# A change to a kernel

A Trainium2 kernel in raw Bass. Each change is traced through the code before it is run; then its result is given, and at the end why.

## The inputs

From the reference program:

~~~python
D_MODEL = 1024
BATCH = 1
SEQ = 1024
DEPTH = 1
MIX_WIDTH = D_MODEL
DA_HEADS = 4
DA_QK_DIM = 64
DA_V_DIM = 2 * DA_QK_DIM
DA_WIDTH = DA_HEADS * DA_V_DIM
Q_BLOCK = 128
ML_HEADS = 4
ML_QK_DIM = 64
ML_V_DIM = 128
ML_WIDTH = ML_HEADS * ML_V_DIM
ML_CONV = 4
ML_CHUNK = 64
FORGET_BIAS_LO = 3.0
FORGET_BIAS_HI = 6.0
REL_BUCKETS = 32
REL_MAX_DIST = 128
N_EXPERTS = 32
TOP_K = 4
D_FF = D_MODEL
SWIGLU_LIMIT = 7.0
SWIGLU_ALPHA = 1.702
MOE_BLOCK = 128
NORM_EPS = 1e-5
DA_Q_COLS = DA_HEADS * 2 * DA_QK_DIM
DA_K_COLS = DA_HEADS * 2 * DA_QK_DIM
DA_V_COLS = DA_WIDTH
ML_Q_COLS = ML_HEADS * ML_QK_DIM
ML_K_COLS = ML_HEADS * ML_QK_DIM
ML_V_COLS = ML_WIDTH
ML_O_COLS = ML_WIDTH
ML_GATE_COLS = 2 * ML_HEADS
IN_COLS = DA_Q_COLS + DA_K_COLS + DA_V_COLS + ML_Q_COLS + ML_K_COLS + ML_V_COLS + ML_O_COLS + ML_GATE_COLS
kernel_name = "hymba_diffattn_mlstm_moe_block"
_drawn_inputs = setup_inputs
def setup_inputs(seed: int = 0) -> dict:
    key = jax.random.key(seed)
    ks = jax.random.split(key, 24)
    def nrm(k, shape, s):
        return s * jax.random.normal(k, shape, jnp.float32)
    forget_b = jnp.linspace(FORGET_BIAS_LO, FORGET_BIAS_HI, ML_HEADS, dtype=jnp.float32)[None] + nrm(ks[10], (DEPTH, ML_HEADS), 0.1)
    input_b = nrm(ks[11], (DEPTH, ML_HEADS), 0.1)
    return {
        "x": jax.random.normal(ks[0], (BATCH, SEQ, D_MODEL), jnp.float32),
        "norm_attn_g": 1.0 + nrm(ks[1], (DEPTH, D_MODEL), 0.02),
        "w_in": nrm(ks[2], (DEPTH, D_MODEL, IN_COLS), D_MODEL ** -0.5),
        "rel_bias_table": nrm(ks[3], (REL_BUCKETS, DA_HEADS), 0.5),
        "lambda_q1": nrm(ks[4], (DEPTH, DA_QK_DIM), 0.1),
        "lambda_k1": nrm(ks[5], (DEPTH, DA_QK_DIM), 0.1),
        "lambda_q2": nrm(ks[6], (DEPTH, DA_QK_DIM), 0.1),
        "lambda_k2": nrm(ks[7], (DEPTH, DA_QK_DIM), 0.1),
        "diff_norm_g": 1.0 + nrm(ks[8], (DEPTH, DA_WIDTH), 0.02),
        "mlstm_conv_w": nrm(ks[9], (DEPTH, ML_CONV, ML_Q_COLS + ML_K_COLS), 0.5),
        "mlstm_conv_b": nrm(ks[12], (DEPTH, ML_Q_COLS + ML_K_COLS), 0.02),
        "mlstm_gate_b": jnp.concatenate([input_b, forget_b], axis=-1),
        "mlstm_o_b": nrm(ks[13], (DEPTH, ML_WIDTH), 0.1),
        "mlstm_norm_g": 1.0 + nrm(ks[14], (DEPTH, ML_WIDTH), 0.02),
        "w_out": nrm(ks[15], (DEPTH, MIX_WIDTH, D_MODEL), MIX_WIDTH ** -0.5),
        "norm_ffn_g": 1.0 + nrm(ks[16], (DEPTH, D_MODEL), 0.02),
        "router_w": nrm(ks[17], (DEPTH, D_MODEL, N_EXPERTS), D_MODEL ** -0.5),
        "router_b": nrm(ks[18], (DEPTH, N_EXPERTS), 0.01),
        "expert_w_gu": nrm(ks[19], (DEPTH, N_EXPERTS, D_MODEL, 2 * D_FF), D_MODEL ** -0.5),
        "expert_b_gu": nrm(ks[20], (DEPTH, N_EXPERTS, 2 * D_FF), 0.01),
        "expert_w_down": nrm(ks[21], (DEPTH, N_EXPERTS, D_FF, D_MODEL), D_FF ** -0.5),
        "expert_b_down": nrm(ks[22], (DEPTH, N_EXPERTS, D_MODEL), 0.01),
        "final_norm_g": 1.0 + nrm(ks[23], (D_MODEL,), 0.02),
    }
def setup_inputs(seed=0):
    import zlib
    import numpy as np
    out = dict(_drawn_inputs(seed))
    spreads = {}
    factors = {'expert_b_gu': 8.0, 'expert_b_down': 8.0, 'final_norm_g': 2.91}
    for name, (base, spread) in spreads.items():
        noise = np.random.default_rng([zlib.crc32(name.encode()), seed]).standard_normal(out[name].shape)
        drawn = base * np.exp(spread * noise) if base else spread * noise
        out[name] = __import__('jax').numpy.asarray(drawn.astype(out[name].dtype))
    for name, factor in factors.items():
        out[name] = (out[name] * factor).astype(out[name].dtype)
    return out
~~~

## The kernel

This version passes the check below. Parts that the changes do not touch are left out, as marked.

~~~python
import math
from contextlib import ExitStack
import numpy as np
import concourse.bass as bass
from concourse import mybir
F32 = mybir.dt.float32
I32 = mybir.dt.int32
U32 = mybir.dt.uint32
ALU = mybir.AluOpType
ACT = mybir.ActivationFunctionType
AX = mybir.AxisListType.X
P = 128
SEQ = 1024
D = 1024
NT = SEQ // P
# ... lines 16 to 18 left out
MLH = 4
# ... lines 20 to 25 left out
NF = D_FF // P
# ... lines 27 to 52 left out
def build(nc, x, norm_attn_g, w_in, rel_bias_table, lambda_q1, lambda_k1, lambda_q2, lambda_k2,
# ... lines 54 to 67 left out
    with ExitStack() as ctx:
# ... lines 69 to 72 left out
        PS = ctx.enter_context(nc.psum_tensor("PS", [P, 8, HALF], F32))
        def bank(b):
            return PS[:, b, :]
# ... lines 76 to 91 left out
        ml_raw = kn(unit10[:, :], 4)
        ml_qk = kn(pairB[:, 0:4096], 4)
# ... lines 94 to 97 left out
        row_a, row_b, row_c = (pairB[0:MLH, 5120 + 1024 * i:6144 + 1024 * i] for i in range(3))
        row_g = pairB[0:MLH, 4096:5120]
        ml_v = unit[0][:, 0:NT * MLH * (DV + 1)].rearrange("p (t h d) -> p t h d", t=NT, h=MLH)
        o_gate = kn(unit11[:, :], 4)
        m_wide = kn(unit[4][:, :], MLH)
        ml_e = kn(unit10[:, 0:1024], 2)
        ml_w = kn(unit10[:, 1024:2048], 2)
        ml_hr = kn(unit10[:, 2048:2560], MLH)
        ml_sq = kn(unit10[:, 2560:3072], MLH)
# ... lines 107 to 109 left out
        ml_fade = kn(scratch[:, 520:520 + MLH * (2 * NT - 3)], 2 * NT - 3)
# ... lines 111 to 115 left out
        prob.append([u[:, 3072:4096] for u in (unit[4], unit10)])
# ... lines 117 to 148 left out
        ident, ones, before = sb("ident", [P, P]), sb("ones", [P, P]), sb("before", [P, P])
# ... lines 150 to 155 left out
        lam = sb("lam", [P, 4])
        a_col, em_col = sb("a_col", [P, NT, MLH]), sb("em_col", [P, NT, MLH])
# ... lines 158 to 181 left out
        (small_in, consts, vec_ps, vec_ready, strip_ps, strip_row_ready, strip_out, strip_in, mean_sq,
         rstd_ready, x_scaled, x_turned, hT_ready, proj_done, proj_evac, conv_done, sig_done, qk_done,
         log_f_part, em_in, em_ready, cols_ps, cols_ready, wide_ps, wide_ready,
         dve_step, act_step, pool_step) = (sem(n) for n in (
             "small_in", "consts", "vec_ps", "vec_ready", "strip_ps", "strip_row_ready", "strip_out",
             "strip_in", "mean_sq", "rstd_ready", "x_scaled", "x_turned", "hT_ready", "proj_done",
             "proj_evac", "conv_done", "sig_done", "qk_done", "log_f_part", "em_in", "em_ready",
             "cols_ps", "cols_ready", "wide_ps", "wide_ready", "dve_step", "act_step",
             "pool_step"))
        (ml_s_done, ml_e_ready, ml_x_ready, ml_w_ready, ml_fade_in, ml_fade_ready, ml_k_ready,
         ml_u_done, ml_c_ready, ml_qd_ready, ml_q_ready, ml_h_done) = (sem(n) for n in (
             "ml_s_done", "ml_e_ready", "ml_x_ready", "ml_w_ready", "ml_fade_in", "ml_fade_ready",
             "ml_k_ready", "ml_u_done", "ml_c_ready", "ml_qd_ready", "ml_q_ready", "ml_h_done"))
        (ml_norm_ready, ml_turned,
         ml_mixed, da_logits, da_max, da_exp, da_a_ready, da_aT_ps, da_aT_ready, da_o_done, da_o_read,
         da_norm_ready, da_turned, da_mixed, w_out_in0, w_out_in1) = (sem(n) for n in (
             "ml_norm_ready", "ml_turned", "ml_mixed", "da_logits", "da_max", "da_exp", "da_a_ready",
             "da_aT_ps", "da_aT_ready", "da_o_done", "da_o_read", "da_norm_ready", "da_turned", "da_mixed",
# ... lines 200 to 202 left out
        (out_proj_done, x1_ready, h2_ready, h2_turned, h2T_ready, logits_done, top_ready, gate_exp,
         chosen_ready, pos_ps, place_read, where_ready, list_clear, list_out, list_in, b_turned, b_ready,
         b_down_in, items_ready, row_ids, acc_in, g_out, g_read, g_ready) = (sem(n) for n in (
             "out_proj_done", "x1_ready", "h2_ready", "h2_turned", "h2T_ready", "logits_done", "top_ready",
             "gate_exp", "chosen_ready", "pos_ps", "place_read", "where_ready", "list_clear", "list_out",
             "list_in", "b_turned", "b_ready", "b_down_in", "items_ready", "row_ids", "acc_in", "g_out",
# ... lines 209 to 217 left out
        lam_ready, lam_exp, item_iotas, b_gu_in, v_ones, yT_clear = (sem(n) for n in (
            "lam_ready", "lam_exp", "item_iotas", "b_gu_in", "v_ones", "yT_clear"))
# ... lines 220 to 232 left out
            return ap.unsqueeze(1).broadcast_to([ap.shape[0], n, ap.shape[1]])
        QKM, Q, K, V, MV, MO, GATE = range(7)
        outs = [(QKM, h, m) for h in range(2) for m in range(4)] + [(GATE, 0, 0)]
        outs += [(MV, 0, t) for t in range(NT)]
        for g in (MO, Q, K):
            outs += [(g, h, m) for h in range(2) for m in range(4)]
        outs += [(V, 0, t) for t in range(NT)]
        N_OUTS = len(outs)
        after_group = {g: 1 + max(o for o, (k, _, _) in enumerate(outs) if k == g) for g in range(7)}
# ... lines 242 to 252 stand in the diff
        def by_parity(ap, n):
            return ap.rearrange("p (g b n) -> p b g n", b=2, n=n)
        da_units = [(t, h) for t in range(NT) for h in range(DAH)]
        da_groups = []
        for t, h in da_units:
            da_groups.append([list(range(j, min(j + 4, t + 1))) for j in range(0, t + 1, 4)])
        N_UNITS = len(da_units)
# ... lines 260 to 266 stand in the diff
        def _(sp):
            first_col = [1536, 0, 512, 1024, 2048, 2560]
            def load_group(g):
                c = first_col[g]
                sp.dma_start(group_w[g], w_in_k[:, :, c:c + HALF]).then_inc(group_in[g], 16)
            for t in range(4):
                sp.dma_start(x_raw[:, t, :], x_rows[t]).then_inc(rows_in[t], 16)
            load_group(QKM)
            for t in range(4, NT):
                sp.dma_start(x_raw[:, t, :], x_rows[t]).then_inc(rows_in[t], 16)
            sp.wait_ge(consts, 1)
            for lo, c in ((0, 3072), (32, 3076)):
                sp.dma_start(gate_w[:, :, lo:lo + 4], w_in_k[:, :, c:c + 4]).then_inc(gate_w_in, 16)
            for g in (MV, MO, Q, K, V):
                load_group(g)
            for n, v in enumerate((lambda_q1, lambda_k1, lambda_q2, lambda_k2)):
# ... lines 283 to 291 left out
            sp.wait_ge(proj_done, after_group[K])
            sp.dma_start(strip, strip_wide.rearrange("h p n -> p h n")).then_inc(strip_in, 16)
            sp.wait_ge(proj_done, after_group[V])
# ... lines 295 to 356 left out
        def _(pool):
            step = Steps(pool, pool_step)
            pool.memset(gate_bias[:, :], 0.0).then_inc(gate_bias_clear, 1)
            step.do(pool.memset(ident[:, :], 0.0))
            pool.affine_select(out=ident[:, :], in_=ident[:, :], compare_op=ALU.not_equal, fill=1.0, base=0,
                               pattern=[[-1, P]], channel_multiplier=1).then_inc(ident_ready, 1)
            pool.memset(gate_w, 0.0).then_inc(consts, 1)
            pool.memset(neg_half[:, :], -0.5).then_inc(consts, 1)
            pool.memset(ones[:, :], 1.0).then_inc(consts, 1)
            step.do(pool.memset(pick, 0.0))
            pool.affine_select(out=pick, in_=pick, compare_op=ALU.not_equal, fill=1.0, base=0,
                               pattern=[[-1, 4], [0, P]], channel_multiplier=1).then_inc(consts, 1)
            pool.memset(strip_row[:, SEQ:STRIP + 1], MASKED).then_inc(strip_row_ready, 1)
            step.do(pool.memset(before[:, :], 1.0))
            pool.affine_select(out=before[:, :], in_=before[:, :], compare_op=ALU.is_gt, fill=0.0, base=0,
                               pattern=[[1, P]], channel_multiplier=-1).then_inc(consts, 1)
# ... lines 373 to 383 left out
            pool.affine_select(out=above, in_=above, compare_op=ALU.is_ge, fill=1e4, base=0,
                               pattern=[[1, P]], channel_multiplier=-1).then_inc(consts, 1)
# ... lines 386 to 469 left out
        def _(pe):
            pe.wait_ge(ident_ready, 1)
            def turn_x(t):
                pe.wait_ge(x_scaled, t + 1)
                if t >= 2:
                    pe.wait_ge(hT_ready, t - 1)
                for k in range(KD):
                    ins = pe.transpose(bank(4 + 2 * (t % 2) + k // 4)[:, P * (k % 4):P * (k % 4) + P],
                                       x_raw[:, t, P * k:P * k + P], ident[:, :])
                ins.then_inc(x_turned, 1)
            def project(o):
                kind, a, b = outs[o]
                ps_bank = bank(out_bank[o])
                if kind < 6:
                    pe.wait_ge(group_in[kind], 16)
                if kind in (QKM, Q, K, MO):
                    pe.wait_ge(hT_ready, 4 * a + 4)
                if 4 <= o < first_shared:
                    pe.wait_ge(proj_evac, o - 3)
                elif o == 0:
                    pe.wait_ge(vec_ready, 1)
                if kind == GATE:
                    pe.wait_ge(gate_w_in, 32)
                    pe.wait_ge(hT_ready, NT)
                for k in range(KD):
                    if kind in (V, MV):
                        ps, lhs, rhs = ps_bank, hT[:, k, P * b:P * b + P], group_w[kind][:, k, :]
                    elif kind == GATE:
                        pe.matmul(ps_bank[0:36, :], gate_w[:, k, :], hT[:, k, 0:HALF], start=(k == 0), stop=(k == KD - 1))
                        ps, lhs, rhs = ps_bank[64:100, :], gate_w[:, k, :], hT[:, k, HALF:SEQ]
                    else:
                        ps, lhs = ps_bank, group_w[kind][:, k, P * b:P * b + P]
                        rhs = hT[:, k, HALF * a:HALF * a + HALF]
                    ins = pe.matmul(ps, lhs, rhs, start=(k == 0), stop=(k == KD - 1))
                ins.then_inc(proj_done, 1)
            turn_x(0)
            pe.wait_ge(gain_rows_in, 16)
            pe.transpose(bank(0)[:, 0:KD], vec_rows[V_GA:V_GA + KD, :], ident[0:KD, 0:KD]).then_inc(vec_ps, 1)
            for t in range(1, 4):
# ... lines 509 to 516 stand in the diff
            pe.wait_ge(table_in, 32)
            for half in range(2):
                pe.matmul(bank(6 + half)[0:DAH, :], table[:, :], one_hot[:, HALF * half:HALF * half + HALF],
# ... lines 520 to 541 stand in the diff
                    pe.wait_ge(ml_mixed, shared[j - 2][1] + 1)
            def ml_scores(t):
                if t:
                    pe.wait_ge(ml_w_ready, t)
                    pe.wait_ge(ml_k_ready, t)
                for h in range(MLH):
                    lo = 64 * (h % 2)
                    ins = pe.matmul(bank(h % 2)[:, P * (h // 2):P * (h // 2) + P], ml_qk[lo:lo + 64, 2 + h // 2, P * t:P * t + P],
                                    ml_qk[lo:lo + 64, h // 2, P * t:P * t + P], start=True, stop=True)
                if t < NT - 1:
                    for b in range(2):
                        ins = pe.transpose(bank(b)[:, 2 * P:3 * P], ml_qk[:, 2 + b, P * t:P * t + P], ident[:, :])
                ins.then_inc(ml_s_done, 1)
# ... lines 555 to 562 left out
            def ml_sums(t):
# ... lines 564 to 568 left out
                for h in range(MLH):
                    c, lo = (DV + 1) * (h // 2), 64 * (h % 2)
                    ins = pe.matmul(bank(2 + h % 2)[:, c:c + DV + 1], ml_w[:, t % 2, P * h:P * h + P],
                                    ml_v[:, t, h, :], start=True, stop=(t == 0))
                    if t:
                        ins = pe.matmul(bank(2 + h % 2)[:, c:c + DV + 1],
                                        ml_qs[lo:lo + 64, t % 2, P * (h // 2):P * (h // 2) + P],
                                        ml_state[lo:lo + 64, t % 2, h // 2, :], start=False, stop=True)
                ins.then_inc(ml_h_done, 1)
            def ml_turn(t, ps):
                pe.wait_ge(ml_norm_ready, t + 1)
# ... lines 580 to 592 stand in the diff
                    project(n)
                    if t < NT - 1:
                        ml_chunk_state(t)
                elif what == "turn":
                    share(j)
                    ml_turn(n, bank(turn_bank[n]))
                else:
                    if step_out == 1 and t + 1 < NT:
                        ml_scores(t + 1)
                    share(j)
                    project(n)
            def da_logit(u):
                t, h = da_units[u]
# ... lines 606 to 612 stand in the diff
                    w = P * min(4, t + 1 - c)
                    for m in range(2):
                        ins = pe.matmul(bank(2 * m + c // 4)[:, 0:w], da_q[64 * m:64 * m + 64, h, P * t:P * t + P],
                                        da_k[64 * m:64 * m + 64, h, P * c:P * c + w], start=True, stop=True)
                ins.then_inc(da_logits, 1)
            def next_bank(what, n):
                banks = RING if u < N_UNITS + 2 else END_RING
                if len(ring) >= len(banks):
                    before_it, m = ring[-len(banks)]
                    pe.wait_ge(ring_read[before_it], m + 1)
                ring_bank[what, n] = banks[len(ring) % len(banks)]
                ring.append((what, n))
                return bank(ring_bank[what, n])
            da_first = [sum(len(x) for x in da_groups[:u]) for u in range(len(da_units))]
            def da_turn_weights(u, n):
# ... lines 628 to 631 left out
                for i, j in enumerate(da_groups[u][n]):
                    ins = pe.transpose(bank(4)[:, P * i:P * i + P], prob[u % 3][0][:, P * j:P * j + P], ident[:, :])
                ins.then_inc(da_aT_ps, 1)
            def da_values(u):
# ... lines 636 to 638 left out
                for n, js in enumerate(da_groups[u]):
                    g = da_first[u] + n
                    pe.wait_ge(da_aT_ready, g + 1)
                    for i, j in enumerate(js):
# ... lines 643 to 645 left out
            def da_turn(t):
                pe.wait_ge(da_norm_ready, t + 1)
                ps = next_bank("mix", t)
                for h in range(DAH):
                    ins = pe.transpose(ps[:, P * h:P * h + P], da_o[:, h, :], ident[:, :])
                ins.then_inc(da_turned, 1)
            def turn_biases(n):
                pe.wait_ge((b_gu_in, b_down_in)[n], 16)
                ps = next_bank("bias", n)
                rows = (b_gu_rows, b_down_rows)[n]
                for f in range((2 * NF, KD)[n]):
                    ins = pe.transpose(ps[:, 32 * f:32 * f + 32], rows[:, P * f:P * f + P], ident[0:N_EXP, 0:N_EXP])
                ins.then_inc(b_turned, 1)
            def out_project(t, half):
                if t == 0 and half == 0:
                    pe.wait_ge(w_out_in0, 16)
                    pe.wait_ge(w_out_in1, 16)
                    pe.wait_ge(ml_mixed, NT)
                pe.wait_ge(da_mixed, t + 1)
                ps = next_bank("half", 2 * t + half)
                for k in range(KD):
                    ins = pe.matmul(ps, (da_mixT, ml_mixT)[k // 4][:, k % 4, P * t:P * t + P],
                                    w_o[k // 4][:, k % 4, HALF * half:HALF * half + HALF],
                                    start=(k == 0), stop=(k == KD - 1))
                ins.then_inc(out_proj_done, 1)
            def turn_x1(t, kb):
                pe.wait_ge(x1_ready, 2 * t + kb + 1)
                ps = next_bank("h2", 2 * t + kb)
                for k in range(4):
                    ins = pe.transpose(ps[:, P * k:P * k + P], x1[:, t % 3, HALF * kb + P * k:HALF * kb + P * k + P],
                                       ident[:, :])
                ins.then_inc(h2_turned, 1)
            def route(t):
# ... lines 679 to 681 left out
                ps = next_bank("logits", t)
                for k in range(KD):
                    ins = pe.matmul(ps[:, 0:N_EXP], h2T[t % 2][:, k, :], rw[:, k, :], start=(k == 0), stop=(k == KD - 1))
                ins.then_inc(logits_done, 1)
            def place(t):
                pe.wait_ge(chosen_ready, t + 1)
                ps = next_bank("place", t)
                ins = pe.matmul(ps[:, 0:N_EXP], before[:, :], mask[:, t % 4, :], start=True, stop=(t == 0))
                if t:
                    ins = pe.matmul(ps[:, 0:N_EXP], ones[:, :], mask_sum[:, t % 4, :], start=False, stop=True)
                if t == NT - 1:
# ... lines 693 to 700 stand in the diff
                if u == 2:
# ... lines 702 to 711 stand in the diff
                        place(t - 1)
                if u % 4 == 1 and 0 <= t < NT - 2:
                    out_project(t, 1)
                if u % 4 == 2 and t >= 0:
                    turn_x1(t, 0)
                    turn_x1(t, 1)
                if u % 4 == 3 and t >= -1:
                    if t >= 0:
                        route(t)
# ... lines 721 to 737 left out
            def turn_rows(i, blocks=2):
                pe.wait_ge(xg_in, 32 * i + 32)
                for q in range(4):
                    for k in range(2):
                        for b in range(blocks):
                            ins = pe.transpose(bank(4 + q)[:, 256 * k + P * b:256 * k + P * b + P],
                                               xg[:, b, P * (2 * q + k):P * (2 * q + k) + P], ident[:, :])
# ... lines 745 to 754 left out
            def turn_y(blocks=2):
                for q in range(2 * blocks):
                    for m in range(4):
                        ins = pe.transpose(bank(4 + q)[:, P * m:P * m + P],
                                           yT[:, 4 * (q % 2) + m, P * (q // 2):P * (q // 2) + P], ident[:, :])
# ... lines 760 to 763 left out
            pe.wait_ge(b_ready, 2)
# ... lines 765 to 767 left out
            n_last, n_next, landed, drained, first_six, all_eight, half = (pe.alloc_register(n) for n in (
                "n_last", "n_next", "landed", "drained", "first_six", "all_eight", "half"))
            pe.load(n_next, item_n[0:1, 0:1])
            pe.reg_mov(n_last, SEQ)
            for reg, value in ((landed, 16), (drained, 1), (first_six, 4), (all_eight, 4), (half, 0)):
# ... lines 773 to 775 left out
            with pe.Fori(0, ITEMS // GROUP + 1) as g:
                with pe.If(GROUP * g < last):
                    with pe.Fori(0, GROUP):
                        i = pe.snap(item, min_val=0, max_val=ITEMS - 1)
                        with pe.If(i < last):
# ... lines 781 to 783 left out
                            with pe.Fori(0, 3) as p:
                                block0 = pe.snap(half, min_val=0, max_val=KD * ITEM)
# ... lines 786 to 806 left out
                                with pe.Else():
                                    with pe.If(p < 2):
# ... lines 809 to 815 left out
                                        pe.reg_mov(half, KD * ITEM)
                                    with pe.Else():
                                        pe.reg_add(first_six, first_six, 5)
                                        pe.reg_mov(half, 0)
# ... lines 820 to 828 left out
        def _(act):
# ... lines 830 to 840 left out
            for ap, row, n in ((norm_ffn_g, V_GF, 8), (diff_norm_g, V_GD, 4),
                               (mlstm_norm_g, V_GM, 4), (mlstm_conv_b, V_CB, 4), (mlstm_o_b, V_OB, 4)):
                act.dma_start(vec_rows[row:row + n, :], ap.rearrange("l (k p) -> (l k) p", p=P)).then_inc(small_in, 16)
# ... lines 844 to 853 left out
            def take_strip():
                for half in range(2):
                    act.wait_ge(strip_ps, half + 1)
                    act.activation(strip_row[:, HALF * half:HALF * half + HALF], bank(6 + half)[0:DAH, :],
                                   ACT.Copy).then_inc(strip_row_ready, 1)
            def take_out(o):
                kind, a, b = outs[o]
                ps = bank(out_bank[o])
                act.wait_ge(proj_done, o + 1)
                if o == 0:
                    act.wait_ge(squared, NT)
                cols = slice(HALF * a, HALF * a + HALF)
                if kind == QKM:
                    ins = act.activation(ml_raw[:, b, cols], ps, ACT.Copy)
                elif kind == GATE:
                    act.activation(gate_rows[0:36, 0:HALF], ps[0:36, :], ACT.Identity, bias=gate_bias[0:36, :])
                    ins = act.activation(gate_rows[0:36, HALF:SEQ], ps[64:100, :], ACT.Identity, bias=gate_bias[64:100, :])
                elif kind == Q:
                    ins = act.activation(da_q[:, b, cols], ps, ACT.Copy, scale=DQ ** -0.5)
                elif kind == K:
                    if (a, b) == (0, 0):
                        act.wait_ge(cols_ready, 2)
                        act.wait_ge(wide_ready, 8)
                    ins = act.activation(da_k[:, b, cols], ps, ACT.Copy)
                elif kind == V:
                    ins = act.activation(da_v[:, b, :], ps, ACT.Copy)
                elif kind == MV:
                    ins = act.activation(ml_v[:, b, :, 0:DV], kn(ps, MLH), ACT.Copy)
                else:
                    if (a, b) == (0, 0):
                        act.wait_ge(vec_ready, 2)
                        act.wait_ge(strip_out, 16)
                    ins = act.activation(o_gate[:, b, cols], ps, ACT.Sigmoid, bias=vec[:, V_OB + b:V_OB + b + 1])
                ins.then_inc(proj_evac, 1)
            for o in range(after_group[MV]):
                take_out(o)
                if o == 3:
                    take_strip()
                if o + 1 == after_group[GATE]:
                    act.wait_ge(proj_evac, o + 1)
                    step.do(act.activation(row_a, gate_rows[32:36, :], ACT.Abs))
                    step.do(act.activation(row_a, row_a, ACT.Exp, scale=-1.0))
# ... lines 896 to 911 stand in the diff
                    act.activation(ml_sq[:, h, :], ml_hr[:, h, :], ACT.Square,
                                   accum_out=small[:, h:h + 1]).then_inc(ml_squared, 1)
            def ml_exp(t):
                act.wait_ge(ml_e_ready, t + 1)
                act.activation(ml_e[:, t % 2, :], ml_e[:, t % 2, :], ACT.Exp, scale=-1.0).then_inc(ml_x_ready, 1)
            def ml_fade_q(t):
                if t >= 2:
                    act.wait_ge(ml_h_done, t - 1)
                for h in range(MLH):
                    lo = 64 * (h % 2)
                    ins = act.activation(ml_qs[lo:lo + 64, t % 2, P * (h // 2):P * (h // 2) + P],
# ... lines 923 to 942 stand in the diff
                for m in range(2):
                    act.wait_ge(da_max, 2 * u + m + 1)
                    p = prob[u % 3][m][:, 0:w]
                    act.activation(p, p, ACT.Exp, bias=small[:, 8 + 4 * (u % 2) + m:9 + 4 * (u % 2) + m],
                                   accum_out=small[:, 10 + 4 * (u % 2) + m:11 + 4 * (u % 2) + m]).then_inc(da_exp, 1)
            def square_x1(t):
                act.wait_ge(x1_ready, 2 * t + 2)
                if t:
                    act.wait_ge(x1_squared, t)
                act.activation(x1_sq, x1[:, t % 3, :], ACT.Square, accum_out=ssq[:, t:t + 1]).then_inc(x1_squared, 1)
            def exp_logits(t):
# ... lines 954 to 956 left out
                act.activation(exp_lg[:, :], lg[:, :], ACT.Exp, bias=small[:, 16:17]).then_inc(gate_exp, 1)
            g = 0
            for u in range(len(da_units) + 2):
                for js in (da_groups[u - 2] if u >= 2 else ()):
                    act.wait_ge(da_aT_ps, g + 1)
                    w = P * len(js)
                    act.activation(probT[:, g % 2, 0:w], bank(4)[:, 0:w], ACT.Copy).then_inc(da_aT_ready, 1)
                    g += 1
                if u % 4 == 2 and u >= 10:
                    square_x1((u - 10) // 4)
                if u % 4 == 1 and u >= 13:
                    exp_logits((u - 13) // 4)
                if u < len(da_units):
# ... lines 970 to 975 stand in the diff
                    if t:
                        act.wait_ge(da_turned, t)
                    act.activation(da_o, kn(bank(6), DAH), ACT.Copy).then_inc(da_o_read, 1)
                    act.wait_ge(da_o_read, t + 1)
                    for h in range(DAH):
                        act.activation(da_sq[:, h, :], da_o[:, h, :], ACT.Square,
                                       accum_out=small[:, h:h + 1]).then_inc(da_squared, 1)
            square_x1(NT - 2)
# ... lines 984 to 1000 left out
            with act.Fori(0, ITEMS // GROUP + 1) as g:
                with act.If(GROUP * g < last):
                    with act.Fori(0, GROUP):
                        i = act.snap(item, min_val=0, max_val=ITEMS - 1)
                        with act.If(i < last):
                            act.wait_ge(cur_b_ready, i + 1)
                            for c in range(4):
                                gate_slot, up_slot = 2 * (c % 2), 2 * (c % 2) + 1
                                act.wait_ge(bank_read[gate_slot], 3 * i + c // 2 + 2)
                                act.activation(glu_s[:, c % 2, :], glu_t[:, c % 2, :], ACT.Sigmoid,
                                               scale=ALPHA).then_inc(sig_ready, 1)
                                act.wait_ge(slab_done[up_slot], 3 * i + c // 2 + 1)
                                for j in range(2):
                                    ins = act.activation(lin_b[:, c % 2, ITEM * j:ITEM * j + ITEM],
                                                         bank(up_slot)[:, ITEM * j:ITEM * j + ITEM], ACT.Identity,
                                                         bias=cur_b[:, NF + 2 * c + j:NF + 2 * c + j + 1])
# ... lines 1017 to 1019 left out
                            for s in range(SLOTS):
                                act.wait_ge(slab_done[s], 3 * i + 3)
                                for j in range(2):
                                    ins = act.activation(yT[:, 2 * s + j, :], bank(s)[:, ITEM * j:ITEM * j + ITEM], ACT.Identity,
                                                         bias=cur_b[:, 2 * NF + 2 * s + j:2 * NF + 2 * s + j + 1])
# ... lines 1025 to 1034 left out
        def _(dve):
# ... lines 1036 to 1064 left out
            for n in range(2):
                step.do(dve.tensor_tensor_reduce(lam_in[:, 2 * n, :], lam_in[:, 2 * n, :], lam_in[:, 2 * n + 1, :], 1.0, 0.0,
                                                 ALU.mult, ALU.add, lam[:, n:n + 1]))
            dve.tensor_scalar(gd_scaled[:, :], vec[:, V_GD:V_GD + 4], 1.0 - LAM_INIT, None,
                              ALU.mult).then_inc(lam_ready, 1)
            dve.wait_ge(log_f_part, 1)
            step.do(dve.tensor_scalar(row_b, gate_rows[32:36, :], 0.0, None, ALU.min))
            step.do(dve.tensor_tensor(row_b, row_b, row_a, ALU.subtract))
# ... lines 1073 to 1079 left out
            running(row_b, row_a, ALU.add)
            step.do(dve.tensor_tensor(row_c, row_g, row_b, ALU.subtract))
            step.do(dve.tensor_scalar(row_a, row_c, 0.0, None, ALU.max))
            running(row_a, row_g, ALU.max)
            dve.tensor_tensor(row_b, row_b, row_a, ALU.add).then_inc(em_in, 1)
            dve.wait_ge(proj_evac, after_group[GATE])
            for m in range(4):
                def tap(n):
                    return vec[:, V_CW + 4 * n + m:V_CW + 4 * n + m + 1]
                step.do(dve.tensor_scalar(ml_qk[:, m, :], ml_raw[:, m, :], tap(3), vec[:, V_CB + m:V_CB + m + 1],
                                          ALU.mult, ALU.add))
                for s in range(1, 4):
                    ins = dve.scalar_tensor_tensor(out=ml_qk[:, m, s:], in0=ml_raw[:, m, :SEQ - s], scalar=tap(3 - s),
                                                   in1=ml_qk[:, m, s:], op0=ALU.mult, op1=ALU.add)
                    if s < 3:
                        step.do(ins)
                    else:
                        ins.then_inc(conv_done, 1)
            for m in range(4):
                dve.wait_ge(sig_done, m + 1)
                dve.scalar_tensor_tensor(out=ml_qk[:, m, :], in0=ml_qk[:, m, :], scalar=1.0 if m < 2 else DQ ** -0.5,
                                         in1=ml_raw[:, m, :], op0=ALU.mult, op1=ALU.mult).then_inc(qk_done, 1)
            dve.wait_ge(cols_ps, 1)
            dve.tensor_copy(a_col[:, :, :], kn(bank(4)[:, 0:32])).then_inc(cols_ready, 1)
            dve.tensor_copy(em_col[:, :, :], kn(bank(4)[:, 32:64])).then_inc(cols_ready, 1)
            dve.wait_ge(proj_evac, after_group[MV])
            dve.memset(ml_v[:, :, :, DV:DV + 1], 1.0).then_inc(v_ones, 1)
            def head_mean_square(squared_heads, tiles):
                dve.wait_ge(squared_heads, MLH * tiles)
# ... lines 1109 to 1127 left out
            def ml_mix(t, ps):
                dve.wait_ge(ml_turned, t + 1)
                dve.tensor_tensor(ml_mixT[:, :, P * t:P * t + P], kn(ps, 4), o_gate[:, :, P * t:P * t + P],
                                  ALU.mult).then_inc(ml_mixed, 1)
            def ml_diag(t):
                if t >= 2:
                    dve.wait_ge(ml_w_ready, t - 1)
                for h in range(MLH):
# ... lines 1136 to 1145 left out
            def ml_queries(t):
                dve.wait_ge(ml_qd_ready, t)
                qs = kn(ml_qs[:, t % 2, :], 2)
                dve.tensor_tensor(qs, qs, ml_qk[:, 0:2, P * t:P * t + P], ALU.mult).then_inc(ml_q_ready, 1)
            def ml_keys(t):
                if t >= 2:
                    dve.wait_ge(ml_u_done, t - 1)
                dve.tensor_tensor(ml_kt[:, t % 2, :].rearrange("p (b h d) -> p b h d", b=2, h=2),
                                  PS[:, 0:2, 2 * P:3 * P].rearrange("p b (h d) -> p b h d", h=2),
                                  wide(ml_fade[:, t, :].rearrange("p (b h) -> p b h", b=2), 64),
                                  ALU.mult).then_inc(ml_k_ready, 1)
            def ml_carry(t):
# ... lines 1158 to 1161 left out
                for h in range(MLH):
# ... lines 1163 to 1167 left out
                    else:
                        ins = dve.scalar_tensor_tensor(out=new, in0=old, scalar=ml_fade[lo:lo + 64, NT - 2 + t, h:h + 1],
                                                       in1=add, op0=ALU.mult, op1=ALU.add)
                ins.then_inc(ml_c_ready, 1)
            dve.wait_ge(wide_ready, 8)
            dve.wait_ge(cols_ready, 2)
            ends = m_wide[:, :, P - 1:SEQ - P:P].rearrange("p h t -> p t h")
            dve.tensor_tensor(ml_fade[:, 0:NT - 1, :], a_col[:, 0:NT - 1, :], ends, ALU.subtract)
            dve.tensor_tensor(ml_fade[:, NT - 1:, :], ends[:, 0:NT - 2, :], ends[:, 1:NT - 1, :],
                              ALU.subtract).then_inc(ml_fade_in, 1)
            dve.wait_ge(consts, 6)
            ml_diag(0)
            ml_diag(1)
            dve.wait_ge(ml_fade_ready, 1)
            for t in range(NT):
# ... lines 1183 to 1194 left out
                if t == 0:
                    dve.wait_ge(proj_evac, after_group[MO])
# ... lines 1197 to 1199 left out
            dve.wait_ge(lam_exp, 1)
            step.do(dve.tensor_tensor(lam[:, 0:1], lam[:, 3:4], lam[:, 2:3], ALU.subtract))
            step.do(dve.tensor_scalar(lam[:, 1:2], lam[:, 0:1], -LAM_INIT, None, ALU.add))
# ... lines 1203 to 1217 left out
            def da_combine(u):
# ... lines 1219 to 1225 left out
                step.do(dve.tensor_tensor(small[:, 22:23], small[:, 21:22], lam[:, 1:2], ALU.mult))
# ... lines 1227 to 1235 left out
            def da_mix(t):
                dve.wait_ge(da_turned, t + 1)
                dve.tensor_tensor(da_mixT[:, :, P * t:P * t + P], kn(bank(ring_bank["mix", t]), 4), wide(gd_scaled[:, :], P),
                                  ALU.mult).then_inc(da_mixed, 1)
            def take_biases(n):
                dve.wait_ge(b_turned, n + 1)
                lo, hi = ((0, 2 * NF), (2 * NF, 2 * NF + KD))[n]
                dve.tensor_copy(b_all[:, :, lo:hi].rearrange("p e f -> p f e"),
                                bank(ring_bank["bias", n])[:, 0:N_EXP * (hi - lo)].rearrange("p (f e) -> p f e", e=N_EXP)) \
                   .then_inc(b_ready, 1)
            def residual(t, half):
                dve.wait_ge(out_proj_done, 2 * t + half + 1)
                dve.wait_ge(x_again_in[t % 3], 16 * (t // 3 + 1))
                cols = slice(HALF * half, HALF * half + HALF)
                dve.tensor_tensor(x1[:, t % 3, cols], bank(ring_bank["half", 2 * t + half]), x1[:, t % 3, cols],
                                  ALU.add).then_inc(x1_ready, 1)
# ... lines 1252 to 1254 left out
            def scale_rows(t):
                dve.wait_ge(x1_ready, 2 * t + 2)
# ... lines 1257 to 1260 left out
            def take_h2T(t):
                for kb in range(2):
                    dve.wait_ge(h2_turned, 2 * t + kb + 1)
                    dve.tensor_tensor(h2T[t % 2][:, 4 * kb:4 * kb + 4, :], kn(bank(ring_bank["h2", 2 * t + kb]), 4),
                                      wide(vec[:, V_GF + 4 * kb:V_GF + 4 * kb + 4], P), ALU.mult).then_inc(h2T_ready, 1)
            def choose(t):
# ... lines 1267 to 1273 left out
                dve.scalar_tensor_tensor(out=lg[:, :], in0=bank(ring_bank["logits", t])[:, 0:N_EXP], scalar=rstd[:, t:t + 1],
# ... lines 1275 to 1296 left out
            def slots(t):
                dve.wait_ge(pos_ps, t + 1)
                ps = bank(ring_bank["place", t])
# ... lines 1300 to 1310 left out
                                         op0=ALU.mult, op1=ALU.add).then_inc(where_ready, 1)
            da_softmax_in(0)
            da_combine(0)
            da_softmax_in(1)
            ml_mean(NT - 1)
            da_combine(1)
            ml_norm(NT - 1)
            ml_mix(NT - 1, bank(ring_bank["ml", NT - 1]))
# ... lines 1319 to 1326 stand in the diff
                        choose(t - 1)
                if u % 4 == 1 and t >= 0:
                    residual(t, 0)
                    if t >= 1:
                        scale_rows(t - 1)
                        slots(t - 1)
                if u % 4 == 2 and t >= 0:
                    residual(t, 1)
# ... lines 1335 to 1478 left out
def kernel(**inputs):
# ... lines 1480 to 1483 left out
    for name, a in [(n, inputs[n]) for n in _INS] + [("buckets", bucket_rows())]:
        a = np.ascontiguousarray(a)
        arrays[f"in_{name}_dram"] = a
        args.append(nc.dram_tensor(f"in_{name}_dram", a.shape, mybir.dt.from_np(a.dtype), kind="ExternalInput").ap())
    args.append(nc.dram_tensor("out_0_dram", (1, SEQ, D), F32, kind="ExternalOutput").ap())
# ... lines 1489 to 1491 left out
~~~

## The check

Each version is built for the chip and then run in the instruction-level simulator with its race detector on. The run must end, and the outputs must be finite and agree with the reference within bounds. A version can fail by a data race, a semaphore race, a deadlock, NaN or inf, wrong values, a read of memory that it has not written, or a refusal by the build. The simulator fills memory that was never written with NaN and refuses most reads of bytes that still belong to an earlier tile.

## Change 1, to the kernel above

~~~diff
--- before.py
+++ after.py
@@ -242,11 +242,15 @@
         def ml_num():
             return PS[:, 2:4, 0:2 * (DV + 1)].rearrange("p b (g d) -> p b g d", g=2)
         first_shared = after_group[MO]
-        shared = []
+        LATE_V = 4
+        shared, chunk_outs = [], []
         for t in range(NT):
-            o = first_shared + 3 * t
-            shared += [("out", o)] + ([("turn", t - 1)] if t else []) + [("out", o + 1), ("out", o + 2)]
+            o = first_shared + (3 * t if t < 4 else 2 * t + 4)
+            chunk_outs.append(range(o, o + (3 if t < 4 else 2)))
+            shared += [("out", o)] + ([("turn", t - 1)] if t else []) + [("out", n) for n in chunk_outs[t][1:]]
+        step_of = {n: (t, k) for t, ns in enumerate(chunk_outs) for k, n in enumerate(ns)}
         out_bank = {o: o % 4 for o in range(first_shared)}
+        out_bank.update({first_shared - 2: 6, first_shared - 1: 7})
         out_bank.update({n: 6 + j % 2 for j, (what, n) in enumerate(shared) if what == "out"})
         turn_bank = {n: 6 + j % 2 for j, (what, n) in enumerate(shared) if what == "turn"}
         turn_bank[NT - 1] = 7
@@ -260,7 +264,7 @@
         N_SMALL = 6 + 4
         RING, END_RING = (5, 7), (0, 1, 2, 3)
         ring, ring_bank = [], {}
-        ring_read = {"ml": ml_mixed, "bias": b_ready, "mix": da_mixed, "half": x1_ready,
+        ring_read = {"v": proj_evac, "ml": ml_mixed, "bias": b_ready, "mix": da_mixed, "half": x1_ready,
                      "h2": h2T_ready, "logits": logits_read, "place": place_read}
         block = ctx.enter_context(nc.Block())
         @block.sync
@@ -509,8 +513,10 @@
                 turn_x(t)
             for o in range(4):
                 project(o)
-            for t in range(4, NT):
-                turn_x(t)
+                if o < 3:
+                    turn_x(4 + o)
+                if o == 2:
+                    turn_x(NT - 1)
             pe.wait_ge(hT_ready, NT)
             pe.wait_ge(small_in, 16 * N_SMALL)
             pe.transpose(bank(5)[:, 0:V_ROWS], vec_rows, ident[0:V_ROWS, 0:V_ROWS]).then_inc(vec_ps, 1)
@@ -520,22 +526,22 @@
                           start=True, stop=True).then_inc(strip_ps, 1)
             for o in range(4, after_group[MV]):
                 project(o)
-            pe.wait_ge(em_ready, 1)
-            pe.wait_ge(consts, 5)
-            for n, row in enumerate((row_c, row_b)):
-                for t in range(NT):
-                    ins = pe.transpose(bank(4)[:, 32 * n + 4 * t:32 * n + 4 * t + 4], row[:, P * t:P * t + P],
-                                       ident[0:MLH, 0:MLH])
-            ins.then_inc(cols_ps, 1)
-            for n, o in enumerate(range(after_group[MV], after_group[MO])):
+            def turn_gate_rows():
+                pe.wait_ge(em_ready, 1)
+                pe.wait_ge(consts, 5)
+                for n, row in enumerate((row_c, row_b)):
+                    for t in range(NT):
+                        ins = pe.transpose(bank(4)[:, 32 * n + 4 * t:32 * n + 4 * t + 4], row[:, P * t:P * t + P],
+                                           ident[0:MLH, 0:MLH])
+                ins.then_inc(cols_ps, 1)
+            def widen(n):
                 if n >= 2:
                     pe.wait_ge(wide_ready, n - 1)
                 pe.matmul(bank(6 + n % 2), pick[0:MLH, n // 2, :], row_a[:, HALF * (n % 2):HALF * (n % 2) + HALF],
                           start=True, stop=True).then_inc(wide_ps, 1)
-                project(o)
             def share(j):
                 if j < 2:
-                    pe.wait_ge(wide_ready, 7 + j)
+                    pe.wait_ge(proj_evac, first_shared - 1 + j)
                 elif shared[j - 2][0] == "out":
                     pe.wait_ge(proj_evac, shared[j - 2][1] + 1)
                 else:
@@ -580,13 +586,23 @@
                 for h in range(MLH):
                     ins = pe.transpose(ps[:, P * h:P * h + P], ml_hr[:, h, :], ident[:, :])
                 ins.then_inc(ml_turned, 1)
-            pe.wait_ge(qk_done, 4)
-            pe.wait_ge(proj_evac, first_shared)
+            for n, o in enumerate(range(after_group[MV], after_group[MO])):
+                if n >= 6:
+                    pe.wait_ge(wide_ready, n + 1)
+                project(o)
+                if n == 0:
+                    turn_gate_rows()
+                if n < 4:
+                    widen(2 * n)
+                    widen(2 * n + 1)
+                if n == 6:
+                    pe.wait_ge(qk_done, 4)
+                    pe.wait_ge(proj_evac, first_shared - 4)
+                    ml_scores(0)
+            pe.wait_ge(proj_evac, first_shared - 2)
             pe.wait_ge(v_ones, 1)
-            ml_scores(0)
             for j, (what, n) in enumerate(shared):
-                t = (n - first_shared) // 3 if what == "out" else n + 1
-                step_out = n - first_shared - 3 * t
+                t, step_out = step_of[n] if what == "out" else (n + 1, None)
                 if what == "out" and step_out == 0:
                     ml_sums(t)
                     share(j)
@@ -606,7 +622,7 @@
                 if u == 0:
                     pe.wait_ge(ml_divided, NT)
                     pe.wait_ge(ml_mixed, NT - 1)
-                    pe.wait_ge(proj_evac, N_OUTS)
+                    pe.wait_ge(proj_evac, N_OUTS - LATE_V)
                 if u:
                     pe.wait_ge(da_max, 2 * u)
                 for c in range(0, t + 1, 4):
@@ -693,8 +709,16 @@
                     pe.matmul(ps[:, N_EXP:2 * N_EXP], ones[:, :], mask_sum[:, t % 4, :], start=True, stop=False)
                     ins = pe.matmul(ps[:, N_EXP:2 * N_EXP], ones[:, :], mask[:, t % 4, :], start=False, stop=True)
                 ins.then_inc(pos_ps, 1)
+            def late_values(u):
+                o = N_OUTS - LATE_V + u
+                next_bank("v", o)
+                out_bank[o] = ring_bank["v", o]
+                project(o)
+            u = 0
             da_logit(0)
+            late_values(0)
             da_logit(1)
+            late_values(1)
             for u in range(2, N_UNITS + 2):
                 t = u // 4 - 2
                 da_turn_weights(u - 2, 0)
@@ -702,10 +726,12 @@
                     ml_turn(NT - 1, next_bank("ml", NT - 1))
                 if u < N_UNITS:
                     da_logit(u)
+                if u < LATE_V:
+                    late_values(u)
                 if len(da_groups[u - 2]) > 1:
                     da_turn_weights(u - 2, 1)
-                if u in (4, 6):
-                    turn_biases(u // 2 - 2)
+                if u in (5, 7):
+                    turn_biases((u - 5) // 2)
                 if u % 4 == 0 and t >= 0:
                     out_project(t, 0)
                     if t >= 1:
@@ -896,16 +922,10 @@
                     act.activation(row_a, row_a, ACT.Ln, bias=ones[0:MLH, 0:1]).then_inc(log_f_part, 1)
             act.wait_ge(em_in, 1)
             act.activation(row_b, row_b, ACT.Exp, scale=-1.0).then_inc(em_ready, 1)
-            for n, o in enumerate(range(after_group[MV], after_group[MO])):
+            def take_wide(n):
                 act.wait_ge(wide_ps, n + 1)
                 act.activation(m_wide[:, n // 2, HALF * (n % 2):HALF * (n % 2) + HALF], bank(6 + n % 2),
                                ACT.Copy).then_inc(wide_ready, 1)
-                take_out(o)
-                if n >= 4:
-                    act.wait_ge(conv_done, n - 3)
-                    act.activation(ml_raw[:, n - 4, :], ml_qk[:, n - 4, :], ACT.Sigmoid).then_inc(sig_done, 1)
-            act.wait_ge(lam_ready, 1)
-            act.activation(lam[:, 2:4], lam[:, 0:2], ACT.Exp).then_inc(lam_exp, 1)
             def ml_square(t):
                 act.wait_ge(ml_divided, t + 1)
                 for h in range(MLH):
@@ -923,20 +943,29 @@
                                          m_wide[lo:lo + 64, h, P * t:P * t + P], ACT.Exp,
                                          bias=m_wide[lo:lo + 64, h, P * t - 1:P * t], scale=-1.0)
                 ins.then_inc(ml_qd_ready, 1)
-            act.wait_ge(ml_fade_in, 1)
-            act.activation(ml_fade[:, :, :], ml_fade[:, :, :], ACT.Exp).then_inc(ml_fade_ready, 1)
-            ml_exp(0)
-            ml_exp(1)
+            for n, o in enumerate(range(after_group[MV], after_group[MO])):
+                if n == 7:
+                    act.wait_ge(lam_ready, 1)
+                    act.activation(lam[:, 2:4], lam[:, 0:2], ACT.Exp).then_inc(lam_exp, 1)
+                    act.wait_ge(ml_fade_in, 1)
+                    act.activation(ml_fade[:, :, :], ml_fade[:, :, :], ACT.Exp).then_inc(ml_fade_ready, 1)
+                    ml_exp(0)
+                    ml_exp(1)
+                take_out(o)
+                if n < 4:
+                    take_wide(2 * n)
+                    take_wide(2 * n + 1)
+                    act.wait_ge(conv_done, n + 1)
+                    act.activation(ml_raw[:, n, :], ml_qk[:, n, :], ACT.Sigmoid).then_inc(sig_done, 1)
             for t in range(NT):
                 if t + 1 < NT:
                     ml_fade_q(t + 1)
                 if t + 2 < NT:
                     ml_exp(t + 2)
-                take_out(first_shared + 3 * t)
-                if t < NT - 1:
-                    ml_square(t)
-                take_out(first_shared + 3 * t + 1)
-                take_out(first_shared + 3 * t + 2)
+                for n in chunk_outs[t]:
+                    take_out(n)
+                    if n == chunk_outs[t][0] and t < NT - 1:
+                        ml_square(t)
             def da_exps(u):
                 t, h = da_units[u]
                 w = P * (t + 1)
@@ -970,6 +999,8 @@
                     da_exps(u)
                 if u == 0:
                     ml_square(NT - 1)
+                if u < LATE_V:
+                    take_out(N_OUTS - LATE_V + u)
                 if u % DAH == 1 and u > DAH:
                     t = u // DAH - 1
                     act.wait_ge(da_o_done, DAH * t + DAH)
@@ -1319,8 +1350,8 @@
             da_softmax_in(2)
             for u in range(3, N_UNITS + 1):
                 t = u // 4 - 2
-                if u in (5, 7):
-                    take_biases(u // 2 - 2)
+                if u in (6, 8):
+                    take_biases((u - 6) // 2)
                 if u % 4 == 0 and t >= 0:
                     da_mix(t)
                     if t >= 1:
~~~

### Trace

1. Hunks in order.
- 242: `chunk_outs`, `step_of`; `out_bank` sends outs 23 and 24 to banks 6 and 7; four V outs leave `shared`.
- 260: `ring_read` gains "v" → `proj_evac`.
- 509: `turn_x(4..7)` is woven between `project(0..3)`; banks 4-7.
- 520: the gate-row turns and widening become functions; `share` waits on `proj_evac` for j < 2.
- 580: MO projections carry the turns, `widen` and, at n == 6, `ml_scores(0)`; new wait values.
- 606, 693, 702: `late_values` for four outs through ring banks 5 and 7; bias turns move to u = 5, 7.
- 896, 923: the ACT queue is reordered to match (`take_wide`, sigmoid, `ml_exp`).
- 970: ACT takes late outs at u < 4.
- 1319: DVE takes biases at u = 6, 8.

2. Numbering. QKM is 0-7, GATE 8, MV 9-16, MO 17-24, Q 25-32, K 33-40, V 41-48; `N_OUTS` = 49, `first_shared` = 25. For t = 0..3 the chunks are 25-27, 28-30, 31-33, 34-36; for t = 4..7, `o = 25 + 2t + 4` gives 37-38, 39-40, 41-42, 43-44. The late outs are 45-48, V tiles 4-7. Every out appears exactly once.

3. Does weaving the x turns stall? `turn_x(4)` waits `hT_ready` ≥ 3 and `turn_x(7)` waits ≥ 6; the projections use banks 0-3, the turns 4-7. `project(0)` waits `hT_ready` ≥ 4 and `vec_ready` ≥ 1. `take_out(0)` waits `squared` NT, but `project(1..3)` need no evacuation, since their wait begins at o = 4. No cycle appears among the printed lines.

4. Banks of the MO outs: 17→1, 18→2, 19→3, 20→0, 21→1, 22→2, 23→6, 24→7. `project(o)` waits `proj_evac` ≥ o−3, so 21 waits for 18 outs (0-17), which clears out 17 from bank 1, and 22 clears out 18 from bank 2. For 23, `pe.wait_ge(wide_ready, n + 1)` with n = 6 is 7, meaning widen(6) has been read from bank 6; for 24 it is 8, covering widen(7) in bank 7. Those two are closed. Inside `widen`, n ≥ 2 waits `wide_ready` ≥ n−1, so each predecessor two back has been read. The strip in banks 6 and 7 is read on ACT after `take_out(3)`, before outs that `project(17)` already requires by `proj_evac` ≥ 14.

5. `ml_scores(0)` runs after `project(23)` is issued. It writes `bank(h % 2)`, banks 0 and 1, columns 0:256 for the scores and 256:384 for the key transposes. Which outs still occupy those banks? Out 20 in bank 0 and out 21 in bank 1. Each evacuation is one `ins.then_inc(proj_evac, 1)` in out order on ACT, so out o is certainly read only when `proj_evac` ≥ o+1: 21 for out 20, 22 for out 21.
The waits are `pe.wait_ge(qk_done, 4)` and `pe.wait_ge(proj_evac, first_shared - 4)`, which is 21. That covers out 20 and leaves out 21 uncovered.

6. Can another wait supply the missing order? ACT's loop runs n = 0: out 17, wides, sigmoid 0; up to n = 3: out 20, wides 6 and 7, sigmoid 3; then n = 4: `take_out(21)`. `qk_done` 4 comes from DVE after `sig_done` 4, raised at n = 3, ahead of `take_out(21)` on ACT. `wide_ready` 7 or 8 is also raised at n = 3. `project(22)` needs `proj_evac` 19 and `project(23)` needs 20. The DVE chain before `qk_done` waits on `proj_evac` only at `after_group[GATE]` = 9. `t` is 0, so the `ml_w_ready` and `ml_k_ready` waits are skipped. Nothing printed orders ACT's read of out 21 before PE's write.

7. Is the overlap real? `take_out(21)` is `act.activation(o_gate[:, b, cols], ps, ACT.Sigmoid, ...)` over all 512 columns of bank 1, 128 partitions. `ml_scores(0)` with h = 1 writes columns 0:128 of the same bank, h = 3 columns 128:256, and the b = 1 transpose 256:384. These are the same bytes and bank. The Trainium skill's PSUM page says a TensorE write and a ScalarE read of one bank and quadrant together are not arbitrated and raise a collision error, so a semaphore must separate them. Whether the two meet in time depends on speed: ACT may be through out 21 while DVE finishes its last product. Ordering by duration is still not ordering by semaphore. This is an unordered write after read.

8. `ml_sums(0)` next: banks 2 and 3. The wait `proj_evac` ≥ `first_shared - 2` = 23 covers out 22 in bank 2, and out 19 in bank 3. This one closes. It stands after `ml_scores(0)`, so it cannot protect bank 1. `share(0)` and `share(1)` wait 24 and 25, which clear outs 23 and 24 from banks 6 and 7.

9. ACT at n == 7 waits `lam_ready`, `ml_fade_in`, and `ml_e_ready` for `ml_exp(0)`, `ml_exp(1)` before `take_out(24)`. `lam_ready` precedes the conv work on DVE. `ml_fade_in` needs `wide_ready` 8 and `cols_ready` 2, both available after n = 3. `ml_diag(0)` and `ml_diag(1)` come before DVE's wait for `ml_fade_ready`; their bodies at lines 1136-1145 are left out. On the printed lines no ring of waits includes out 24.

10. Conv waits at n < 4: `act.wait_ge(conv_done, n + 1)` needs DVE to have passed `proj_evac` 9 and em_in, both earlier. `turn_gate_rows` after `project(17)` needs `em_ready`, which ACT raises before `take_out(17)`. No stall.

11. Late values. Ring entries run: out 45→5, 46→7, ml turn 7→5 (waits `proj_evac` 46), 47→7 (waits 47), 48→5 (waits `ml_mixed` 8), bias 0→7 (waits `proj_evac` 48), bias 1→5 (waits 49). ACT takes 45..48 at u = 0..3, after `da_exps(u)`; `da_logit(0)` waits `proj_evac` 45, which is 49−4. `ml_square(7)` precedes `take_out(45)`, and depends on `ml_divided`, already required by `da_logit(0)`. `out_bank[o]` is set while PE is traced, before the ACT body. `u = 0` gives `next_bank` its variable before the first call. V tiles 4-7 are first used for t = 4, many units later.
What `hT` and the V weights share memory with is left out.

12. Bias turns at u = 5, 7 on PE and takes at u = 6, 8 on DVE keep one order; at u = 8 `take_biases(1)` precedes `da_mix(0)`, so the ring wait on `b_ready` can be met.

13. Weighing. The one fault found is `proj_evac` ≥ 21 where bank 1 still holds out 21: PE's score write and ACT's sigmoid read of the same PSUM bytes are unordered. It arises early, before any of the late-value paths. A detector that goes by ordering should report it even when the timings happen to miss. Wrong values could follow from the same overlap but would be met later. The forecast is a data race in PSUM bank 1.

Verdict before the run: it fails with a data race (chance of passing: 7 in 100).

### Result

The version failed with a data race.

~~~text
PsumBankConflict: PSUM bank conflict (core 0): PE WRITE(PS) and the earlier Activation READ(PS) both use PSUM bank 1, partitions 0-31, and nothing orders them: the earlier instruction is Activation instruction #62 and engine PE is only synchronized with Activation instructions through #61.
Prior Instruction I-3563 : ACT Activation wait:S[proj_done]>=22 out=[dt.float32@unit11_set+512:[[4096, 128], [1, 512]]] in=[dt.float32@PS_set+512:[[4096, 128], [1, 512]], dt.float32@vec_set+44:[[48, 128], [1, 1]], 1, 0] func=ActivationFunctionType.Sigmoid  update:S[proj_evac]++1
Current Instruction I-1103 :  PE Matmult out=[dt.float32@PS_set+512:[[4096, 128], [1, 128]]] in=[dt.float32@pairB_set+524288:[[8192, 64], [1, 128]], dt.float32@pairB_set+526336:[[8192, 64], [1, 128]]] start_tensor_calc=True stop_tensor_calc=True tile_size=(64, 128) tile_position=(64, 0) 
~~~

## Trying a fix

Step 5 found it: `wait:S[proj_done]>=22` is the sigmoid of out 21, `PS_set+512` is bank 1, and the PE write is the h = 1 matmul of `ml_scores(0)`. `first_shared - 4` is 21; reading out 21 needs 22, so the wait needs `first_shared - 3`.

~~~diff
--- before.py
+++ after.py
@@ -598,5 +598,5 @@
                 if n == 6:
                     pe.wait_ge(qk_done, 4)
-                    pe.wait_ge(proj_evac, first_shared - 4)
+                    pe.wait_ge(proj_evac, first_shared - 3)
                     ml_scores(0)
             pe.wait_ge(proj_evac, first_shared - 2)
~~~

At 22, ACT's reads of outs 20 and 21 are both complete before banks 0 and 1 are written. PE has already issued out 21, and ACT reaches it at n = 4 before any wait needing `ml_scores(0)`, so no ring of waits forms. The waits of 23, 24 and 25 cover the next banks. What remains is a hidden second fault: the late V outs keep `hT` and the V weights live into the attention units, and their aliases are left out. Chance of passing: 77 in 100.

The patched version passed the check.

The pass shows the raised wait settles the reported conflict and that no second fault appears in the simulator; the patched version was not run on a chip. The patch cures the fault: `ml_scores(0)` now starts after out 21 is read. It gives up the overlap of those writes with that read and keeps every other part of the change. A wait for 22 before the bank 1 writes alone would also order the pair, since bank 0 needs only 21; it was not run.

## Why change 1 failed

The rule comes from the message and the PSUM skill page: two engines may not touch one bank and quadrant unordered. By that page a chip does not arbitrate; an overlap raises `PSUM_COLLISION` and mostly gives the reader wrong data, so a chip run could end in error or give wrong values, depending on timing (not run). Before the change, `pe.wait_ge(proj_evac, first_shared)` stood before `ml_scores(0)` and covered every MO out.

The trace in hindsight. The forecast of a data race in bank 1 was right. Steps 5 and 6 decided it, and step 7 named the pair of accesses that the message shows.

The patched version differs from the failing one only in that wait, so its pass settles for the simulator the doubts of steps 3, 9 and 11: no stall from the woven turns or from ACT's waits at n == 7, and no fault from the late values, their shared memory included. Those steps leaned partly on left-out lines: the code that raises `hT_ready`, the `ml_diag` body, and the memory behind `hT` and the V weights.

To carry over. When a PSUM-writing step is moved earlier among evacuated outputs, list the last output in each bank it writes and check that some wait orders the write after that output's read. Where the only order is an in-order evacuation count, the count waited for must be at least that output's index plus one. Here banks 0 and 1 needed 21 and 22, so one wait for both banks has to be the larger.
